# A change to a kernel

A Trainium2 kernel in raw Bass. Each change is traced through the code before it is run; then its result is given, and at the end why.

## The inputs

From the reference program:

~~~python
D_MODEL = 2048
BATCH = 1
SEQ = 256
DEPTH = 1
D_FF = 5632
A_HEADS = 8
A_HEAD_DIM = 128
Q_LORA = 512
KV_LORA = 256
IDX_HEADS = 16
IDX_DIM = 128
TOPK_MAX = 256
Q_BLOCK = 128
B_HEADS = 8
B_HEAD_DIM = 128
CONV_WIDTH = 4
CHUNK = 64
B_WIDTH = B_HEADS * B_HEAD_DIM
D_MIX = A_HEADS * A_HEAD_DIM + B_WIDTH
IN_SPLITS = (Q_LORA, KV_LORA, IDX_DIM, IDX_HEADS, B_WIDTH, B_WIDTH, B_WIDTH, B_WIDTH, B_HEADS, B_HEADS)
D_IN = sum(IN_SPLITS)
DEEPNORM_ALPHA = (2.0 * DEPTH) ** 0.25
DEEPNORM_BETA = (8.0 * DEPTH) ** -0.25
EPS = 1e-6
kernel_name = 'hybrid_dsa_gdn_macaron_block'
~~~

The reference program's inputs, by name, type and shape:

~~~text
x: float32 [1, 256, 2048]
ffn1_w_gate: float32 [1, 2048, 5632]
ffn1_w_up: float32 [1, 2048, 5632]
ffn1_w_down: float32 [1, 5632, 2048]
ln1_g: float32 [1, 2048]
ln1_b: float32 [1, 2048]
w_in: float32 [1, 2048, 5024]
q_norm_g: float32 [1, 512]
kv_norm_g: float32 [1, 256]
w_uq: float32 [1, 512, 8, 128]
w_uk: float32 [1, 8, 128, 256]
w_uv: float32 [1, 8, 256, 128]
w_q_idx: float32 [1, 512, 2048]
k_idx_ln_g: float32 [1, 128]
k_idx_ln_b: float32 [1, 128]
conv_w: float32 [1, 4, 3072]
a_log: float32 [1, 8]
dt_bias: float32 [1, 8]
o_norm_g: float32 [1, 128]
w_out: float32 [1, 2048, 2048]
ln2_g: float32 [1, 2048]
ln2_b: float32 [1, 2048]
ffn2_w_gate: float32 [1, 2048, 5632]
ffn2_w_up: float32 [1, 2048, 5632]
ffn2_w_down: float32 [1, 5632, 2048]
ln3_g: float32 [1, 2048]
ln3_b: float32 [1, 2048]
~~~

## The kernel

This version passes the check below. Parts that the changes do not touch are left out, as marked.

~~~python
from contextlib import ExitStack
import concourse.bass as bass
from concourse import mybir
ALU = mybir.AluOpType
ACT = mybir.ActivationFunctionType
F32 = mybir.dt.float32
F32R = mybir.dt.float32r
I32 = mybir.dt.int32
AX_X = mybir.AxisListType.X
P = 128
BANK = 512
EPS = 1e-6
ALPHA = 2.0 ** 0.25
UNIT_KT = 2
RAW_SLOTS = 8
SPLIT_SLOTS = 3
LEAD = 2
EDGES = 6
# ... lines 19 to 21 left out
KB = 1024
# ... lines 23 to 33 left out
class Stream:
# ... lines 35 to 50 left out
    def loaded(self, p, it, u):
        n = self.phases[p].units
        if u >= n:
            it, u = it + 1, u - n
# ... lines 55 to 57 left out
    def freed(self, p, it, u, slots):
        n = self.phases[p].units
        over = u >= n
        if over:
            it, u = it + 1, u - n
# ... lines 63 to 78 left out
def hybrid_block(nc, x, x_t, ffn1_w_gate, ffn1_w_up, ffn1_w_down, ln1_g, ln1_b, w_in, q_norm_g, kv_norm_g,
                 w_uq, w_uk, w_uv, w_q_idx, k_idx_ln_g, k_idx_ln_b, conv_w, a_log, dt_bias, o_norm_g,
                 w_out, ln2_g, ln2_b, ffn2_w_gate, ffn2_w_up, ffn2_w_down, ln3_g, ln3_b, out):
    T = x.shape[1] // P
# ... lines 83 to 88 left out
    AH, AD = w_uq.shape[2], w_uq.shape[3]
    ID = k_idx_ln_g.shape[1]
    IH = w_q_idx.shape[2] // ID
    BH = a_log.shape[1]
# ... lines 93 to 95 left out
    S = T * P
    RT = KR // P
    QT = QR // P
# ... lines 99 to 111 left out
    F1GU, F1D, WA, WZ, WB, WC, WQI, WUQ, WO, F2GU, F2D = range(11)
    QI_CHUNKS, UQ_CHUNKS, QU = IH * ID // BANK, AH * AD // BANK, QT // UNIT_KT
# ... lines 114 to 126 left out
    n0 = {F1GU: 0, F1D: 11, WA: 15, WZ: 16, WB: 17, WC: 23, WQI: 26, WUQ: 30, WO: 32, F2GU: 36, F2D: 47}
    n1 = {F1GU: 0, WA: 11, F2GU: 12}
    with ExitStack() as ctx:
# ... lines 130 to 162 left out
        cqT = mz("cqT", 90.5, [P, QT, 2, S], F32R)
# ... lines 164 to 172 left out
        aT = mz("aT", 82.5, [P, T, BH, P])
        aiT = mz("aiT", 16, [P, T, BH, P])
        yinv = mz("yinv", 32.5, [P, T, BH, P // 2])
        lev = mz("lev", 36.5, [P, T, BH, P // 2])
        xinv = mz("xinv", 40.5, [P, T, BH, P // 2])
        t1 = mz("t1", 8, [P, T, BH, P // 2])
        thz = mz("thz", 12, [P, 2, BANK])
        yfull = mz("yfull", 74.5, [P, T, BH, P])
        small = mz("small", 98.5, [P, 24, T, BH])
        qidxT = at("qidxT", base + 56 * KB, [P, IH, S])
        qT = at("qT", base + 72 * KB, [P, AH, S])
# ... lines 184 to 206 left out
        ident = at("ident", cz, [P, P])
# ... lines 208 to 228 left out
        acc0 = psum("acc0", [P, 2, BANK])
        acc1 = psum("acc1", [P, 2, BANK])
        tp = psum("tp", [P, 4, BANK])
# ... lines 232 to 238 left out
        sem = Sems()
        raw_loaded = [sem(f"raw_loaded{i}") for i in range(RAW_SLOTS)]
        hi_done, lo_done, unit_used = sem("hi_done"), sem("lo_done"), sem("unit_used")
        acc0a_done = sem("acc0a_done")
        acc0_free = [sem("acc0a_free"), sem("acc0b_free")]
# ... lines 244 to 247 left out
        def load_unit(sp, p, it, u, src):
            s = ring_place(u, st.phases[p].units, RAW_SLOTS)
            free = st.freed(p, it, u, RAW_SLOTS)
            if free is not None:
                wait(sp, lo_done, free)
            sp.dma_start(raw[:, s, :, 0:src.shape[2]], src).then_inc(raw_loaded[s], 16)
        def cut_width(p, it, u):
            ph = st.phases[p]
            return ph.width if u < ph.units or (isinstance(it, int) and it < ph.iters - 1) else BANK
        def split_place(p, it, u):
            n = st.phases[p].units
            if p in EXITS and isinstance(it, int) and it == st.phases[p].iters - 1:
                if u >= n:
                    s = u - n
                    last = [v for v in range(n - EDGES) if ring_place(v, n, SPLIT_SLOTS) == s]
                    return whi, wlo, s, st.index(p, it, last[-1] + 1 if last else 0)
                if u >= n - EDGES:
                    slot = u - n + EDGES
                    return edge_hi, edge_lo, slot, st.index(p, it, 0 if p == WO else EDGE_FREE + 2 * slot)
            if p in ENTRIES and isinstance(it, int) and it == 0:
                if SPLIT_SLOTS <= u < SPLIT_SLOTS + EDGES and u < n:
                    return edge_hi, edge_lo, u - SPLIT_SLOTS, st.index(p, it, u - SPLIT_SLOTS - EDGES + 1)
                if u < n:
                    s = ring_place(u, n, SPLIT_SLOTS)
                    last = [v for v in range(u) if ring_place(v, n, SPLIT_SLOTS) == s
                            and not SPLIT_SLOTS <= v < SPLIT_SLOTS + EDGES]
                    return whi, wlo, s, st.index(p, it, last[-1] + 1) if last else None
            return whi, wlo, ring_place(u % n, n, SPLIT_SLOTS), st.freed(p, it, u, SPLIT_SLOTS)
        def split_hi(act, p, it, u):
            n, w = st.phases[p].units, cut_width(p, it, u)
            hi, _, s, free = split_place(p, it, u)
            r = ring_place(u % n, n, RAW_SLOTS)
            act.wait_ge(raw_loaded[r], st.loaded(p, it, u))
            if free is not None:
                wait(act, unit_used, free)
            act.activation(hi[:, s, :, 0:w], raw[:, r, :, 0:w], ACT.Copy).then_inc(hi_done, 1)
        def split_lo(dve, p, it, u):
            n, w = st.phases[p].units, cut_width(p, it, u)
            hi, lo, s, _ = split_place(p, it, u)
            r = ring_place(u % n, n, RAW_SLOTS)
            dve.wait_ge(hi_done, st.index(p, it, u + 1))
            dve.tensor_tensor(lo[:, s, :, 0:w], raw[:, r, :, 0:w], hi[:, s, :, 0:w].bitcast(F32),
                              ALU.subtract).then_inc(lo_done, 1)
        def token_mm(pe, p, it, u, acc, half, stat, kt0, first, last):
            w_hi, w_lo, s, _ = split_place(p, it, u)
            width = st.phases[p].width
            o = acc[:, half, 0:width]
            for k in range(UNIT_KT):
                kt = kt0 + k
                hi = stat[:, kt, 0, half * P:half * P + P]
                lo = stat[:, kt, 1, half * P:half * P + P]
                pe.matmul(o, hi, w_hi[:, s, k, 0:width], start=first and k == 0, stop=False)
# ... lines 300 to 306 stand in the diff
            for half in range(2):
                if first and n_chunk is not None:
                    wait(pe, free[half], n_chunk)
                if moving == "w":
                    ins = token_mm(pe, p, it, u, acc, half, stat, kt0, first, last)
                else:
                    for c in range(2):
                        cols = slice((2 * half + c) * P, (2 * half + c) * P + P)
                        o = acc[:, half, c * S:c * S + S]
                        for k in range(UNIT_KT):
                            hi, lo = stat[:, kt0 + k, 0, :], stat[:, kt0 + k, 1, :]
                            end = last and k == UNIT_KT - 1
                            pe.matmul(o, whi[:, s, k, cols], hi, start=first and k == 0 and c == 0,
                                      stop=False, skip_group_check=True)
                            pe.matmul(o, whi[:, s, k, cols], lo, start=False, stop=False,
                                      skip_group_check=True)
                            ins = pe.matmul(o, wlo[:, s, k, cols], hi, start=False, stop=end,
# ... lines 324 to 329 stand in the diff
            for half in range(2):
                for u in range(n - by_tile, n):
                    if half == 0:
                        pe.wait_ge(lo_done, st.index(p, it, u + 1))
                    if half == 1 and entry and u >= n - 2:
                        tile_to_xT_pe(pe, entry, u - n + 2, 0)
                    ins = token_mm(pe, p, it, u, acc0, half, stat, 2 * u, u == 0, u == n - 1)
                    if half == 1:
                        ins.then_inc(unit_used, 1)
                if half == 0:
                    ins.then_inc(acc0a_done, 1)
# ... lines 341 to 344 left out
        def first_units_pe(pe):
            for v, (c, k) in enumerate(FIRST):
# ... lines 347 to 349 left out
                else:
                    if k > 0:
                        pe.wait_ge(sem("xT_lo"), k // 2 + 1)
                    unit_mm(pe, F1GU, 0, v, (acc0, acc1)[c], (acc0_free, acc1_free)[c], 0, "w", xT, 2 * k, k == 0,
                            k == KU - 1, acc0a_done if c == 0 else None)
        def quarter_of(e, q, t):
            return 2 * OUT_CHUNKS * (e - 1) + NORM_ORDER.index((q, t)) + 1
        def quarter_bank(q, t):
            return tp[:, NORM_ORDER.index((q, t)) % 4]
        def tile_to_xT_pe(pe, e, q, t):
# ... lines 360 to 364 left out
            for k in range(4):
                ins = pe.transpose(quarter_bank(q, t)[:, k * P:k * P + P],
                                   resid[:, t, (4 * q + k) * P:(4 * q + k + 1) * P], ident[:])
            ins.then_inc(sem("xT_ps"), 1)
        def tile_to_xT_act(act, e, q, t):
            act.wait_ge(sem("xT_ps"), quarter_of(e, q, t))
            act.activation(xT[:, 4 * q:4 * q + 4, 0, t * P:t * P + P],
                           quarter_bank(q, t).rearrange("p (k s) -> p k s", k=4), ACT.Copy).then_inc(sem("xT_hi"), 1)
        def tile_to_xT_dve(dve, e, q, t):
            dve.wait_ge(sem("xT_hi"), 4 + quarter_of(e, q, t))
            dve.tensor_tensor(xT[:, 4 * q:4 * q + 4, 1, t * P:t * P + P],
                              quarter_bank(q, t).rearrange("p (k s) -> p k s", k=4),
                              xT[:, 4 * q:4 * q + 4, 0, t * P:t * P + P].bitcast(F32),
                              ALU.subtract).then_inc(sem("xT_lo"), 1)
        ENTRY = [(c, k) for half_k in range(2) for c in range(2) for k in range(4 * half_k, 4 * half_k + 4)]
        def entry_units(pe, e, p):
            def half_unit(v, half):
# ... lines 382 to 384 left out
                if k == 0:
                    pe.wait_ge((acc0_free, acc1_free)[c][half], (n0, n1)[c][p])
# ... lines 387 to 389 left out
                elif c == 0 and k == KU - 1:
                    ins.then_inc(acc0a_done, 1)
# ... lines 392 to 455 left out
        def first_hi(act, kt, landed, done):
            act.wait_ge(landed, 16)
            act.activation(xT[:, kt, 0, :], x_raw[:, kt, :], ACT.Copy).then_inc(done, 1)
        def to_xT_act(act, q):
            if q == 0:
                first_hi(act, slice(0, UNIT_KT), sem("x_first"), sem("xT_hi_first"))
                split_first_hi(act)
                split_hi(act, F1GU, 0, 1)
                first_hi(act, slice(UNIT_KT, 4), sem("x_loaded0"), sem("xT_hi"))
                return
            first_hi(act, slice(4 * q, 4 * q + 4), sem(f"x_loaded{q}"), sem("xT_hi"))
# ... lines 467 to 470 left out
        def first_lo(dve, kt, hi, n, done):
            dve.wait_ge(hi, n)
            dve.tensor_tensor(xT[:, kt, 1, :], x_raw[:, kt, :], xT[:, kt, 0, :].bitcast(F32),
                              ALU.subtract).then_inc(done, 1)
        def to_xT_dve(dve, q):
            if q == 0:
                first_lo(dve, slice(0, UNIT_KT), sem("xT_hi_first"), 1, sem("xT_lo_first"))
                split_first_lo(dve)
                split_lo(dve, F1GU, 0, 1)
                first_lo(dve, slice(UNIT_KT, 4), sem("xT_hi"), 1, sem("xT_lo"))
                return
            first_lo(dve, slice(4 * q, 4 * q + 4), sem("xT_hi"), q + 1, sem("xT_lo"))
# ... lines 483 to 494 left out
        def norm_columns(dve, e, t, cols, done):
            dve.wait_ge(sem("ln_rstd"), T * e + t + 1)
            dve.wait_ge(sem("ln_gains"), 32 * (e + 1))
            dve.scalar_tensor_tensor(out=resid[:, t, cols], in0=resid[:, t, cols], scalar=mv[:, t, 0:1],
                                     in1=ln_g[:, cols], op0=ALU.subtract, op1=ALU.mult).then_inc(sem("ln_mid"), 1)
            dve.wait_ge(sem("ln_mid"), done)
# ... lines 501 to 526 left out
        def norm_gains(pool, g, b):
            for dst, src in ((ln_g, g), (ln_b, b)):
                pool.dma_start(dst[:], src.to_broadcast([P, D])).then_inc(sem("ln_gains"), 16)
# ... lines 530 to 539 left out
        def split_first_hi(act):
            for k, (landed, done) in enumerate(((sem("raw_first"), sem("first_split")), (raw_loaded[0], hi_done))):
                act.wait_ge(landed, 16)
                act.activation(whi[:, 0, k, :], raw[:, 0, k, :], ACT.Copy).then_inc(done, 1)
        def split_first_lo(dve):
            for k, (hi, done) in enumerate(((sem("first_split"), sem("first_split")), (hi_done, lo_done))):
                dve.wait_ge(hi, 1)
                dve.tensor_tensor(wlo[:, 0, k, :], raw[:, 0, k, :], whi[:, 0, k, :].bitcast(F32),
                                  ALU.subtract).then_inc(done, 1)
# ... lines 549 to 590 left out
        def hT_act(act, f, c):
            act.wait_ge(sem("hT_ps"), c + f * GATE_CHUNKS)
            act.activation(hT[:, bass.ds(4 * (c - 1), 4), 0, :], tp_pair(0), ACT.Copy).then_inc(sem("hT_hi"), 1)
# ... lines 594 to 598 left out
        def gate_times_up(dve, f, c):
            dve.wait_ge(unit_used, st.index(GU[f], c, 0))
            for t in range(T):
                dve.wait_ge(acc0_free[t], c + n0[GU[f]])
# ... lines 603 to 638 left out
        def ffn_act(act, f, last):
            def gate_up(c, prev):
# ... lines 641 to 643 left out
                for u in range(LEAD if prev or f == 0 else ENTRY_SPLITS, 2 * KU + LEAD):
# ... lines 645 to 649 left out
                    if u == gate_read:
# ... lines 651 to 653 left out
                        act.activation(gated[:], acc0[:], ACT.Tanh, scale=0.5).then_inc(sem("tanh_gate"), 1)
# ... lines 655 to 666 left out
        def resid_add(dve, p, c, scale, in_phase, t):
            cols = bass.ds(c * BANK, BANK)
            if t == 0:
                dve.wait_ge(acc0a_done, c + (n0[p] + 1))
            else:
                dve.wait_ge(unit_used, st.index(p, c, in_phase))
            dve.scalar_tensor_tensor(out=resid[:, t, cols], in0=acc0[:, t], scalar=scale,
                                     in1=resid[:, t, cols], op0=ALU.mult, op1=ALU.add)\
               .then_inc(acc0_free[t], 1)
        def resid_stats(dve, p, c, t):
            dve.wait_ge(acc0_free[t], c + (n0[p] + 1))
# ... lines 678 to 685 left out
        def into_resid(dve, p, c, scale, in_phase):
            split_lo(dve, p, c, in_phase)
            resid_add(dve, p, c, scale, in_phase, 0)
            split_lo(dve, p, c, in_phase + 1)
# ... lines 690 to 692 left out
        def ffn_dve(dve, f, last):
            def gate_up(c, prev):
# ... lines 695 to 699 left out
                for u in range(LEAD if prev or f == 0 else ENTRY_SPLITS, 2 * KU + LEAD):
                    split_lo(dve, GU[f], c, u)
# ... lines 702 to 705 left out
                    if u == gate_read:
                        dve.wait_ge(sem("tanh_gate"), c + (f * GATE_CHUNKS + 1))
                        for t in range(T):
                            dve.scalar_tensor_tensor(out=gated[:, t], in0=gated[:, t], scalar=1.0, in1=acc0[:, t],
                                                     op0=ALU.add, op1=ALU.mult).then_inc(acc0_free[t], 1)
# ... lines 711 to 713 left out
            def down(c, tail, lead):
                if tail:
                    gate_times_up(dve, f, GATE_CHUNKS)
                for u in range(LEAD, DOWN_U + lead):
                    split_lo(dve, DN[f], c, u)
# ... lines 719 to 729 left out
            down(OUT_CHUNKS - 1, False, 0 if last else SPLIT_SLOTS)
        NEG = -1e30
        SOFTMAX = [(0, slice(0, AH)), (1, slice(0, AH // 2)), (1, slice(AH // 2, AH))]
        EXPS = (AH, AH + AH // 2, 2 * AH)
        CAUSAL_FILL, TAKEN = -3e38, -3.3e38
        G8 = BH // 2
        GROUPS = [(t, hh) for t in range(T) for hh in range(2)]
        SQ_ORDER = [(i, t, hh) for i in (1, 0) for t, hh in GROUPS]
        SQ_GROUPS = len(SQ_ORDER)
        LEVELS = 5
        ITEMS = 3 * T * LEVELS + 2 * T
# ... lines 741 to 746 stand in the diff
        def sm(name):
            return small[:, NAMES.index(name)]
        def two(name):
            i = NAMES.index(name)
            return small[:, i:i + 2].rearrange("p a t h -> p (a t h)")
        def sm_group(name, t, hh):
# ... lines 753 to 757 left out
        def heads8(bank):
            return bank.rearrange("p (h c) -> p h c", h=BH)
# ... lines 760 to 765 left out
        def token_bank(g):
            return acc1[:, g % 2]
        def v_bank(n):
            return tp[:, n % 2]
        def sum_bank(n):
# ... lines 771 to 790 stand in the diff
                load_unit(sp, WA, 0, v, in_v[:, 2 * k:2 * k + 2, c * A_W:(c + 1) * A_W])
            for p, iters, width, col0 in ((WZ, 1, C_W, A_COLS + 3 * BW + C_ITERS * C_W),
                                          (WB, B_ITERS, BANK, A_COLS), (WC, C_ITERS, C_W, A_COLS + 3 * BW)):
                with sp.Fori(0, iters) as c:
                    for u in range(KU):
# ... lines 796 to 798 left out
            for p, view, chunks in ((WQI, qi_v, QI_CHUNKS), (WUQ, uq_v, UQ_CHUNKS)):
                for j in range(chunks):
                    for u in range(QU):
                        load_unit(sp, p, 0, j * QU + u, view[:, 2 * u:2 * u + 2, j * BANK:(j + 1) * BANK])
# ... lines 803 to 806 left out
        def mixer_pool(pool):
            pool.wait_ge(unit_used, st.index(WA, 0, 0))
            for dst, src, n in ((cq_g, q_norm_g, QR), (ckv_g, kv_norm_g, KR), (ki_g, k_idx_ln_g, ID),
                                (ki_b, k_idx_ln_b, ID)):
                pool.dma_start(dst[:], src.to_broadcast([P, n])).then_inc(sem("latent_gains"), 16)
            for dst, src, n in ((alog, a_log, BH), (dtb, dt_bias, BH), (og, o_norm_g, BD)):
                pool.dma_start(dst[:], src.to_broadcast([P, n])).then_inc(sem("delta_gains"), 16)
# ... lines 814 to 872 left out
            for lvl in range(1, LEVELS + 1):
                for t in range(T):
                    if lvl == 1:
                        pool.wait_ge(sem("kk_m"), 4 * (t + 1))
                    elif lvl == 2 and t == 0:
                        pool.wait_ge(sem("y_zero"), 1)
                        pool.wait_ge(sem("t1_ps"), 1)
                    else:
                        pool.wait_ge(sem("t1_ps"), T * (lvl - 2) + t + 1)
                    pool.tensor_tensor(lev[:, t], aT[:, t, :, 0:HALF],
                                       pair_quarter[:, lvl].unsqueeze(1).to_broadcast([P, BH, HALF]), ALU.mult)\
                        .then_inc(sem("lev"), 1)
                if lvl == 1:
                    pool.wait_ge(unit_used, st.index(WQI, 0, 0))
                    pool.dma_start(wuk[:], w_uk.rearrange("(t r) h d -> r t h d", r=P)).then_inc(sem("wuk"), 16)
                    pool.wait_ge(sem("qk_m"), 4)
                    pool.wait_ge(sem("lev"), T)
                    pool.memset(yfull[LOWER, :, :, 0:HALF], 0.0).then_inc(sem("y_zero"), 1)
# ... lines 891 to 934 left out
        def mixer_act(act):
            def read_tile(p, c, units, dst, t, col0=0):
                if t == 0:
                    act.wait_ge(acc0a_done, c + (n0[p] + 1))
# ... lines 939 to 941 left out
                act.activation(dst[:, t, bass.ds(c * w + col0, w)], acc0[:, t, 0:w], ACT.Copy)\
                   .then_inc(acc0_free[t], 1)
            def read_latents(c, t):
                act.wait_ge(unit_used, st.index(WA, 0, (KU + 4, 2 * KU)[c]))
                act.activation(lat[:, t, c * A_W:c * A_W + A_W], (acc0, acc1)[c][:, t, 0:A_W], ACT.Copy)\
                   .then_inc((acc0_free, acc1_free)[c][t], 1)
# ... lines 948 to 957 left out
            def latent_squares(t):
                act.wait_ge(acc0_free[t], n0[WZ])
# ... lines 960 to 975 left out
            def qkv_chunk(c, prev):
# ... lines 977 to 986 left out
                for half in range(2):
                    if half == 0:
                        act.wait_ge(acc0a_done, c + (n0[WB] + 1))
                    else:
                        act.wait_ge(unit_used, st.index(WB, c, KU))
                    act.activation(xs[:, 2 * half:2 * half + 2, TAPS - 1:], halves(acc0[:, half]), ACT.Copy)\
                       .then_inc(acc0_free[half], 1)
# ... lines 994 to 998 left out
            def square_group(g):
# ... lines 1000 to 1002 left out
                if g < 4:
                    act.activation(group(ktok, *GROUPS[g]), heads4(token_bank(g)), ACT.Copy).then_inc(sem("ktok"), 1)
            for c in range(C_ITERS):
                for u in range(LEAD, KU + LEAD):
                    i = c * KU + u
                    split_hi(act, WC, c, u)
                    if i == 2:
                        act.wait_ge(sem("lat_ps"), 1)
                        act.activation(cqT[:, :, 0, :], tp_pair(0), ACT.Copy).then_inc(sem("cqT_hi"), 1)
                    if i == 3:
                        act.activation(ckvT[:], halves(tp[:, 2]), ACT.Copy).then_inc(sem("latT"), 1)
                        act.activation(kidxT[:], tp[:, 3, 0:S], ACT.Copy).then_inc(sem("latT"), 1)
# ... lines 1015 to 1020 left out
                    if i == 10:
                        act.wait_ge(sem("cum_ps"), 1)
                        for n, name in enumerate(("eg", "ekd")):
                            act.activation(sm(name).rearrange("p t h -> p (t h)"), tp[:, 3, 16 * n:16 * n + 16],
# ... lines 1025 to 1030 left out
                    if 13 <= i < 17:
                        n = i - 13
                        act.wait_ge(sem("v_ps"), n + 1)
                        act.activation(group(vb, *GROUPS[n]), heads4(v_bank(n)), ACT.Copy).then_inc(sem("vtok"), 1)
# ... lines 1035 to 1037 left out
                        act.activation(group(dT, *GROUPS[n]), group(dT, *GROUPS[n]), ACT.Exp).then_inc(sem("dT"), 1)
                    if 17 <= i < 21:
                        n = i - 17
                        act.wait_ge(sem("kbT_ps"), n + 1)
                        wait(act, sem("kk_ps"), n - 1)
                        act.activation(kbT[:, n % 2], heads4(kbT_bank(n)), ACT.Copy).then_inc(sem("kbT"), 1)
# ... lines 1044 to 1079 stand in the diff
                    wait(act, sem("z"), w - 2)
                    act.activation(thz[:, w % 2], zab[:, t, cols], ACT.Tanh, scale=0.5).then_inc(sem("thz"), 1)
            for i in range(SCORE_ITEMS):
                n = (i % T + 1) * P
                act.wait_ge(sem("score_ps"), i + 1)
                if i >= 4:
                    act.wait_ge(sem("score_acc"), 4 * (i // T - 2) + i % T + 3)
                act.activation(relu[:, i % 4, :, 0:n], score_bank(i)[:, :, 0:n], ACT.Relu).then_inc(sem("relu"), 1)
            for pair in range(AH // 2):
                act.wait_ge(sem("kT_ps"), pair + 1)
                act.activation(kT[:, 2 * pair:2 * pair + 2, :], kT_bank(pair), ACT.Copy).then_inc(sem("kT"), 1)
            split_hi(act, WO, 0, LEAD)
            def exps(i, some=slice(0, AH)):
                t, heads = SOFTMAX[i]
                act.wait_ge(sem("att_nmax"), i + 1)
                prob = (prob0, prob1)[t]
                for h in range(*heads.indices(AH))[some]:
                    act.activation(prob[:, h], prob[:, h], ACT.Exp, scale=A_SCALE, bias=nmax[:, t, h:h + 1],
                                   accum_out=psumm[:, t, h:h + 1]).then_inc(sem("prob_exp"), 1)
            def four(name, done, b, dst, acc, scale=1.0):
                act.wait_ge(sem(name + "_ps"), done)
                act.activation(dst[:, 4 * b:4 * b + 4, :], heads4(acc[:, b]), ACT.Copy, scale=scale)\
                   .then_inc(sem(name), 1)
            def values(t):
                act.wait_ge(sem("vatt_ps"), t + 1)
                act.activation(vatt[:, t], all_heads((acc1, acc0)[t]), ACT.Copy).then_inc(sem("vatt"), 1)
            values(0)
            exps(0, slice(0, 3))
# ... lines 1108 to 1110 left out
            exps(0, slice(3, AH))
# ... lines 1112 to 1115 left out
            act.activation(o_first[:], all_heads(acc0), ACT.Copy).then_inc(sem("o_out"), 1)
# ... lines 1117 to 1122 left out
            act.activation(pT0[:, :, 0:P], tp[:, 0:2].rearrange("p b (h q) -> p (b h) q", h=4), ACT.Copy)\
               .then_inc(sem("pT_part0"), 1)
            act.wait_ge(sem("oq_ps"), 1)
            act.activation(o_state[:], all_heads(acc0), ACT.Copy).then_inc(sem("o_out"), 1)
            def second_keys(i):
                act.wait_ge(sem("pT_ps"), i + 1)
                act.activation(pT1[:, SOFTMAX[i][1]], heads4(pT_bank(i, 1)), ACT.Copy).then_inc(sem(f"pT_part{i}"), 1)
            second_keys(1)
            act.wait_ge(sem("o1_ps"), 1)
            act.activation(o_second[:], all_heads(acc1), ACT.Copy).then_inc(sem("o_out"), 1)
            second_keys(2)
            def oT_hi(h):
                act.wait_ge(sem("oT_ps"), h + 1)
                act.activation(xT[:, h, 0, :], o_bank(h), ACT.Copy).then_inc(sem("oT_hi"), 1)
# ... lines 1137 to 1163 left out
        def mixer_dve(dve):
# ... lines 1165 to 1168 left out
            def key_stats():
                for t in range(T):
                    dve.wait_ge(acc0_free[t], n0[WZ])
# ... lines 1172 to 1179 left out
            def latent_norms(t):
                dve.wait_ge(sem("lat_rs"), 4)
                dve.wait_ge(sem("latent_gains"), 64)
                dve.scalar_tensor_tensor(out=lat[:, t, key], in0=lat[:, t, key], scalar=kmv[:, t, 0:1],
                                         in1=ki_g[:], op0=ALU.subtract, op1=ALU.mult).then_inc(sem("k_mid"), 1)
# ... lines 1185 to 1196 left out
            def conv(c, half, steps):
                dve.wait_ge(acc0_free[half], c + (n0[WB] + 1))
                for step in steps:
                    tap = TAPS - 1 - step
                    for j in (2 * half, 2 * half + 1):
                        dst = qkvT[:, bass.ds(4 * c + j, 1), :].rearrange("p a s -> p (a s)")
# ... lines 1203 to 1215 left out
            def gate_inputs():
                for t in range(T):
                    dve.wait_ge(acc0_free[t], n0[WB])
# ... lines 1219 to 1255 left out
            def decay_differences(n):
# ... lines 1257 to 1259 left out
                for k in range(G8):
                    h = G8 * hh + k
                    dve.scalar_tensor_tensor(out=dT[:, t, h], in0=sum_bank(n)[:, k * P:k * P + P],
                                             scalar=sm("lk")[:, t, h:h + 1], in1=not_ahead[:],
                                             op0=ALU.subtract, op1=ALU.add).then_inc(sem("dT_diff"), 1)
# ... lines 1265 to 1275 left out
            def kk_times_decay(n):
# ... lines 1277 to 1279 left out
                for rows, cols in ((UPPER, slice(0, P)), (LOWER, LOWER)):
                    heads = slice(G8 * hh, G8 * hh + G8)
                    dve.tensor_tensor(aT[rows, t, heads, 0:cols.stop - cols.start], heads4(v_bank(n))[rows, :, cols],
                                      dT[rows, t, heads, cols], ALU.mult).then_inc(sem("kk_m"), 1)
            def qk_times_decay(n):
                t, hh = GROUPS[n]
                dve.wait_ge(sem("qk_ps"), n + 1)
                dve.wait_ge(sem("dT"), n + 1)
                dve.tensor_tensor(group(aiT, t, hh), heads4(sum_bank(n)), group(dT, t, hh), ALU.mult)\
                   .then_inc(sem("qk_m"), 1)
            def y_first(t):
                dve.wait_ge(sem("kk_m"), 4 * (t + 1))
                dve.tensor_tensor(yinv[:, t], aT[:, t, :, 0:HALF],
                                  pair_quarter[:, 0].unsqueeze(1).to_broadcast([P, BH, HALF]), ALU.mult)\
                   .then_inc(sem("pairs"), 1)
                dve.wait_ge(sem("pairs"), t + 1)
                dve.tensor_tensor(yinv[:, t], ident_quarter[:].unsqueeze(1).to_broadcast([P, BH, HALF]),
                                  yinv[:, t], ALU.subtract).then_inc(sem("y0"), 1)
            dve.wait_ge(sem("masks"), MASKS)
            for c in range(C_ITERS):
                for u in range(LEAD, KU + LEAD):
                    i = c * KU + u
                    split_lo(dve, WC, c, u)
# ... lines 1303 to 1306 left out
                    if i == 4:
                        dve.wait_ge(sem("cqT_hi"), 1)
                        dve.tensor_tensor(cqT[:, :, 1, :], tp_pair(0), cqT[:, :, 0, :].bitcast(F32), ALU.subtract)\
# ... lines 1310 to 1319 left out
                    if i == 11:
                        dve.wait_ge(sem("decays"), 2)
                        dve.tensor_copy(sm("gc").rearrange("p t h -> p (t h)"), tp[:, 3, 0:T * BH])\
# ... lines 1323 to 1332 left out
                    if 19 <= i < 23:
                        kk_times_decay(i - 19)
                    if i in (23, 25):
                        y_first((i - 23) // 2)
                    if i == 24:
# ... lines 1338 to 1348 stand in the diff
                        if lvl < LEVELS:
                            dve.tensor_tensor(yinv[:, t], yinv[:, t], heads8(y_bank(t)), ALU.subtract)\
# ... lines 1351 to 1363 stand in the diff
                    if w < 6:
                        dve.wait_ge(sem("thz"), i + 1)
                        dve.scalar_tensor_tensor(out=zab[:, t, cols], in0=thz[:, (i + 1) % 2], scalar=1.0,
                                                 in1=zab[:, t, cols], op0=ALU.add, op1=ALU.mult)\
                           .then_inc(sem("z"), 1)
# ... lines 1369 to 1374 left out
            for pair in range(SCORE_ITEMS // T):
                for hh in range(2):
                    for t in range(T):
                        i, n, h = T * pair + t, (t + 1) * P, 2 * pair + hh
                        dve.wait_ge(sem("relu"), i + 1)
                        src, dst, w = relu[:, i % 4, hh, 0:n], score[:, t, 0:n], widx[:, t, h:h + 1]
                        if h == 0:
                            dve.tensor_scalar(dst, src, w, None, ALU.mult).then_inc(sem("score_acc"), 1)
                        else:
                            dve.wait_ge(sem("score_acc"), T * (h - 1) + t + 1)
                            dve.scalar_tensor_tensor(out=dst, in0=src, scalar=w, in1=dst, op0=ALU.mult, op1=ALU.add)\
# ... lines 1386 to 1404 left out
            for t in range(T):
                n = (t + 1) * P
                dve.wait_ge(sem("sel_raw"), t + 1)
                dve.tensor_scalar(sel[:, t, 0:n], sel[:, t, 0:n], 1.0, -NEG, ALU.subtract, ALU.mult)\
                   .then_inc(sem("sel_raw"), 1)
            def logits(t, heads):
                n = (t + 1) * P
                for h in heads:
# ... lines 1413 to 1416 left out
                                             op0=ALU.mult, op1=ALU.add).then_inc(sem("att_z"), 1)
            def select(i):
                t, heads = SOFTMAX[i]
                n, m = (t + 1) * P, heads.stop - heads.start
                prob = (prob0, prob1)[t][:, heads]
# ... lines 1422 to 1431 stand in the diff
                t, heads = SOFTMAX[i]
                n, m = (t + 1) * P, heads.stop - heads.start
                prob = (prob0, prob1)[t][:, heads]
                dve.wait_ge(sem("prob_exp"), EXPS[i])
                dve.reciprocal(pinv[:, t, heads], psumm[:, t, heads]).then_inc(sem("pinv"), 1)
                dve.wait_ge(sem("pinv"), i + 1)
                dve.tensor_tensor(prob, prob, pinv[:, t, heads].unsqueeze(2).to_broadcast([P, m, n]), ALU.mult)\
# ... lines 1439 to 1442 left out
            split_lo(dve, WO, 0, LEAD)
# ... lines 1444 to 1446 left out
            for b in range(2):
                dve.wait_ge(sem("nkcd_ps"), b + 1)
                dve.tensor_scalar(nkcdT[:, 4 * b:4 * b + 4, :], heads4(acc0[:, b]), -1.0, None, ALU.mult)\
# ... lines 1450 to 1472 left out
            def oT_lo(h):
                dve.wait_ge(sem("oT_hi"), h + 1)
                dve.tensor_tensor(xT[:, h, 1, :], o_bank(h), xT[:, h, 0, :].bitcast(F32), ALU.subtract)\
# ... lines 1476 to 1501 left out
            for q in range(2):
                split_lo(dve, WO, 0, 4 + q)
                dve.wait_ge(sem("y_hi"), q + 1)
                rows = xT[:, AH + 4 * q:AH + 4 * q + 4, :, :]
# ... lines 1506 to 1517 left out
        def mixer_pe(pe):
# ... lines 1519 to 1551 left out
            def v_tokens(n):
# ... lines 1553 to 1557 left out
                for k in range(G8):
                    ins = pe.transpose(v_bank(n)[:, k * P:k * P + P], vT_of(G8 * hh + k, t), ident[:])
# ... lines 1560 to 1570 left out
            def kb_transposed(n):
# ... lines 1572 to 1575 left out
                for k in range(G8):
                    ins = pe.transpose(kbT_bank(n)[:, k * P:k * P + P], kb[:, n % 2, k], ident[:])
# ... lines 1578 to 1588 left out
            def qk_mm(n):
# ... lines 1590 to 1592 left out
                wait(pe, sem("qk_m"), n - 1)
                for k in range(G8):
                    h = G8 * hh + k
                    ins = pe.matmul(sum_bank(n)[:, k * P:k * P + P], kT_of(h, t), qT_of(h, t), start=True, stop=True)
                ins.then_inc(sem("qk_ps"), 1)
            def cols64(h):
                return slice(h * HALF, h * HALF + HALF)
            def x_first(t):
                pe.wait_ge(sem("y0"), t + 1)
# ... lines 1602 to 1628 stand in the diff
                            ins = pe.matmul(y_bank(t)[rows, cols64(h)], t1[rows, t, h], yinv[rows, t, h],
                                            start=True, stop=True)
                    else:
                        ins = pe.matmul(y_bank(t)[UPPER, cols64(h)], t1[LOWER, t, h], yfull[LOWER, t, h, LOWER],
                                        start=True, stop=True)
# ... lines 1634 to 1646 stand in the diff
                unit_mm(pe, WC, c, u, acc0, acc0_free, c + n0[WC], "w", xT, 2 * u, u == 0, u == KU - 1, acc0a_done)
                if i < 2:
                    token_major(i)
                if 4 <= i < 2 + SQ_GROUPS:
                    token_major(i - 2)
                if i == 6:
# ... lines 1653 to 1657 left out
                if 14 <= i < 18:
                    kb_transposed(i - 14)
                if 16 <= i < 20:
                    kk_mm(i - 16)
                if 18 <= i < 22:
                    qk_mm(i - 18)
# ... lines 1664 to 1677 stand in the diff
                    pe.wait_ge(sem("qk_m"), 4)
                if i == 2:
                    pe.wait_ge(sem("y_up"), y_ups(LEVELS + 1, T - 1))
                wait(pe, sem("relu"), i - 3)
                for hh in range(2):
                    h = 2 * (i // T) + hh
                    ins = pe.matmul(score_bank(i)[:, hh, 0:n], qidxT[:, h, t * P:t * P + P], kidxT[:, 0:n],
# ... lines 1685 to 1687 left out
            for half in range(2):
                pe.wait_ge(acc0_free[half], n0[WO])
            for pair in range(AH // 2):
                for j in range(2):
                    for r in range(RT):
                        ins = pe.matmul(kT_bank(pair)[:, j, :], wuk[:, r, 2 * pair + j, :], ckvT[:, r, :],
# ... lines 1694 to 1696 left out
            for t in (1, 0):
                n = (t + 1) * P
                for h in range(AH):
                    pe.wait_ge(sem("kT"), h // 2 + 1)
                    ins = pe.matmul((att_first, att_second)[t](h)[:, 0:n], qT[:, h, t * P:t * P + P], kT[:, h, 0:n],
# ... lines 1702 to 1705 left out
            for t in range(T):
                if t == 1:
                    pe.wait_ge(sem("att_z"), AH)
                for b in range(2):
                    for r in range(RT):
                        ins = pe.matmul((acc1, acc0)[t][:, b], ckvT[:, r, t * P:t * P + P], wuv[:, 4 * b:4 * b + 4, r, :],
                                        start=r == 0, stop=r == RT - 1)
                ins.then_inc(sem("vatt_ps"), 1)
            def head_cols(h):
                return slice((h % 4) * P, (h % 4) * P + P)
            def pT_transposes(i):
# ... lines 1717 to 1719 left out
                for k, h in enumerate(range(*SOFTMAX[i][1].indices(AH))):
                    if i == 0:
                        ins = pe.transpose(tp[:, k // 4, head_cols(k)], prob0[:, h, :], ident[:])
                    else:
                        pe.transpose(pT_bank(i, 0)[:, head_cols(k)], prob1[:, h, 0:P], ident[:])
                        ins = pe.transpose(pT_bank(i, 1)[:, head_cols(k)], prob1[:, h, P:S], ident[:])
# ... lines 1726 to 1804 left out
        def _(sp):
            def load_x_tiles(kt, landed):
                sp.dma_start(x_raw[:, kt, :], x_t[:, kt, :]).then_inc(landed, 16)
            def load_x(q):
                load_x_tiles(slice(UNIT_KT if q == 0 else 4 * q, 4 * q + 4), sem(f"x_loaded{q}"))
            load_x_tiles(slice(0, UNIT_KT), sem("x_first"))
# ... lines 1811 to 1822 left out
        def _(pool):
            pool.memset(ident[:], 1.0).then_inc(sem("ident"), 1)
            pool.memset(half_neg[:], -0.5).then_inc(sem("ident"), 1)
            pool.wait_ge(sem("ident"), 2)
            pool.affine_select(out=ident[:], in_=ident[:], compare_op=ALU.is_equal, fill=0.0, base=0,
                               pattern=[[-1, P]], channel_multiplier=1).then_inc(sem("ident"), 1)
# ... lines 1829 to 1848 left out
        def _(pe):
            pe.wait_ge(sem("ident"), 3)
# ... lines 1851 to 1879 left out
~~~

## The check

Each version is built for the chip and then run in the instruction-level simulator with its race detector on. The run must end, and the outputs must be finite and agree with the reference within bounds. A version can fail by a data race, a semaphore race, a deadlock, NaN or inf, wrong values, a read of memory that it has not written, or a refusal by the build. The simulator fills memory that was never written with NaN and refuses most reads of bytes that still belong to an earlier tile. The race detector takes semaphore waits and drains, with what follows from them, as order. Queue order serves between TensorE's matmuls and transposes, except in the row-tile case below; on another engine it does not order a compute instruction's write after an earlier compute instruction's read, whatever the distance. It also counts as data races, when nothing orders them, two engines on one PSUM bank and 32-partition quadrant, reads included; two matmuls from different row tiles of one tiling mode into one bank and quadrant; and two Pool instructions in which different Q7 cores both read or both write the same 16 partitions, the cores being counted from each operand's start partition. A wait on an engine's compute instruction covers its earlier compute instructions. Most reads of SBUF or PSUM bytes last written under another tensor's name are refused, padding included.

## Change 1, to the kernel above

~~~diff
--- before.py
+++ after.py
@@ -300,7 +300,8 @@
                 pe.matmul(o, hi, w_lo[:, s, k, 0:width], start=False, stop=False)
                 ins = pe.matmul(o, lo, w_hi[:, s, k, 0:width], start=False, stop=last and k == UNIT_KT - 1)
             return ins
-        def unit_mm(pe, p, it, u, acc, free, n_chunk, moving, stat, kt0, first, last, a_done=None):
+        def unit_mm(pe, p, it, u, acc, free, n_chunk, moving, stat, kt0, first, last, a_done=None,
+                    behind_half=None):
             n = st.phases[p].units
             s = ring_place(u, n, SPLIT_SLOTS)
             pe.wait_ge(lo_done, st.index(p, it, u + 1))
@@ -324,6 +325,8 @@
                                             skip_group_check=True)
                 if half == 0 and last and a_done is not None:
                     ins.then_inc(a_done, 1)
+                if half == 0 and behind_half is not None:
+                    behind_half(0)
             ins.then_inc(unit_used, 1)
         def exit_units(pe, p, stat, by_tile, entry):
             n, it = st.phases[p].units, st.phases[p].iters - 1
@@ -741,6 +744,7 @@
         HALF = P // 2
         UPPER, LOWER = slice(0, HALF), slice(HALF, P)
         QUARTERS = (UPPER, LOWER)
+        CROSSED = BH // 2
         NAMES = ["xa", "ax", "spl", "sp", "beta", "tb", "g", "eg", "ekd", "gc", "rq", "rk",
                  "c1", "c2", "c3", "vbs", "qs", "qs2", "sso", "ro", "co", "lq", "lk"]
         assert len(NAMES) <= 24
@@ -771,20 +775,32 @@
             return tp[:, 2 + n % 2]
         def kbT_bank(n):
             return acc1[:, n % 2]
-        def x_bank(t):
+        def x_at(t, rows, h):
+            return tp[rows, 2 * t + h // CROSSED, (h % CROSSED) * HALF:(h % CROSSED) * HALF + HALF]
+        def x_all(t, rows):
+            return tp[rows, 2 * t:2 * t + 2, 0:CROSSED * HALF].rearrange("p b (h c) -> p b h c", h=CROSSED)
+        def by_bank(heads):
+            return heads.rearrange("p (b h) c -> p b h c", b=2)
+        def y_bank(t):
             return acc1[:, t]
-        def y_bank(t):
-            return tp[:, t]
         def item(m):
             return m // (3 * T) + 1, (m // T) % 3, m % T
         def latent_stage(w):
             return (WQI, w) if w < QI_CHUNKS * QU else (WUQ, w - QI_CHUNKS * QU)
         LATENT_UNITS = (QI_CHUNKS + UQ_CHUNKS) * QU
-        def items_behind(w):
-            return range(*{1: (0, 6), 3: (6, 12), 5: (12, 18), 7: (18, 24), 8: (24, 28), 9: (28, 32), 10: (32, 34)}.get(w, (0, 0)))
+        def items_behind(w, half):
+            pair = 2 * w + half - 3
+            return range(T * pair, T * pair + T) if 0 <= pair < ITEMS // T else ()
         def y_ups(lvl, t):
             done = T * (lvl - 1) + t + 1
-            return done + (t + 1 if lvl == LEVELS else T if lvl > LEVELS else 0)
+            return done + 3 * (t + 1 if lvl == LEVELS else T if lvl > LEVELS else 0)
+        def across(rows):
+            return LOWER if rows is UPPER else UPPER
+        def quarter_pairs():
+            for k in range(CROSSED):
+                for h, crossed in ((k, False), (CROSSED + k, True)):
+                    for rows in QUARTERS:
+                        yield h, rows, across(rows) if crossed else rows
         def mixer_loads(sp):
             in_v = w_in[0].rearrange("(k p) n -> p k n", p=P)
             for v, (c, k) in enumerate(ENTRY):
@@ -1044,36 +1060,42 @@
                     if u >= KU:
                         read_tile(WC, c, KU, zab, u - KU)
             def x_first(t):
+                last = slice(CROSSED, BH)
+                act.wait_ge(sem("y0"), t + 1)
+                act.wait_ge(sem("qk_ps"), 4)
+                act.activation(t1[:, t, last], yinv[:, t, last], ACT.Copy).then_inc(sem("x0"), 1)
                 act.wait_ge(sem("x0_ps"), t + 1)
-                act.activation(xinv[:, t], heads8(x_bank(t)), ACT.Copy).then_inc(sem("x0"), 1)
+                act.activation(xinv[:, t], heads8(y_bank(t)), ACT.Copy).then_inc(sem("x0"), 1)
+                act.wait_ge(sem("x0"), 2 * t + 1)
+                for rows in QUARTERS:
+                    act.activation(yinv[across(rows), t, last], t1[rows, t, last], ACT.Copy).then_inc(sem("y_cross"), 1)
             x_first(0)
             for w in range(LATENT_UNITS):
                 p, u = latent_stage(w)
-                if w % 2 == 0:
-                    split_hi(act, p, 0, u + LEAD)
-                if u % QU == QU - 1:
-                    j, dst = u // QU, (qidxT if p == WQI else qT)
-                    for half in range(2):
+                split_hi(act, p, 0, u + LEAD)
+                if w == 0:
+                    x_first(1)
+                for half in range(2):
+                    if u % QU == QU - 1:
+                        j, dst = u // QU, (qidxT if p == WQI else qT)
                         if half == 0:
                             act.wait_ge(acc0a_done, n0[p] + j + 1)
                         else:
                             act.wait_ge(unit_used, st.index(p, 0, u + 1))
                         act.activation(dst[:, 4 * j + 2 * half:4 * j + 2 * half + 2, :], halves(acc0[:, half]),
                                        ACT.Copy).then_inc(acc0_free[half], 1)
-                if w == 0:
-                    x_first(1)
-                for m in items_behind(w):
-                    lvl, kind, t = item(m)
-                    if kind == 0:
-                        act.wait_ge(sem("t1_ps"), T * (lvl - 1) + t + 1)
-                        rows = slice(0, P) if lvl <= LEVELS else LOWER
-                        act.activation(t1[rows, t], heads8(x_bank(t)[rows]), ACT.Copy).then_inc(sem("t1"), 1)
-                    if kind == 2:
-                        act.wait_ge(sem("x_ps"), T * (lvl - 1) + t + 1)
-                        rows = slice(0, P) if lvl < LEVELS else UPPER
-                        act.activation(xinv[rows, t], heads8(x_bank(t)[rows]), ACT.Copy).then_inc(sem("x_up"), 1)
-                if w % 2:
-                    split_hi(act, p, 0, u + LEAD)
+                    for m in items_behind(w, half):
+                        lvl, kind, t = item(m)
+                        if kind == 0:
+                            act.wait_ge(sem("t1_ps"), T * (lvl - 1) + t + 1)
+                            if lvl == 1:
+                                act.wait_ge(sem("y_cross"), 2 * t + 2)
+                            rows = slice(0, P) if lvl <= LEVELS else LOWER
+                            act.activation(by_bank(t1[rows, t]), x_all(t, rows), ACT.Copy).then_inc(sem("t1"), 1)
+                        if kind == 2:
+                            act.wait_ge(sem("x_ps"), T * (lvl - 1) + t + 1)
+                            rows = slice(0, P) if lvl < LEVELS else UPPER
+                            act.activation(by_bank(xinv[rows, t]), x_all(t, rows), ACT.Copy).then_inc(sem("x_up"), 1)
                 if 1 <= w < 5:
                     t, cols = (w - 1) // 2, slice(BANK * ((w - 1) % 2), BANK * ((w - 1) % 2) + BANK)
                     act.wait_ge(acc0_free[t], n0[WQI])
@@ -1338,11 +1360,10 @@
                         qk_times_decay(2)
             for w in range(LATENT_UNITS):
                 p, u = latent_stage(w)
-                if w % 2 == 0:
-                    split_lo(dve, p, 0, u + LEAD)
+                split_lo(dve, p, 0, u + LEAD)
                 if w == 0:
                     qk_times_decay(3)
-                for m in items_behind(w):
+                for m in (*items_behind(w, 0), *items_behind(w, 1)):
                     lvl, kind, t = item(m)
                     if kind == 1:
                         dve.wait_ge(sem("y_ps"), T * (lvl - 1) + t + 1)
@@ -1351,13 +1372,13 @@
                                .then_inc(sem("y_up"), 1)
                         elif lvl == LEVELS:
                             for rows in QUARTERS:
-                                dve.tensor_tensor(yfull[rows, t, :, rows], yinv[rows, t], heads8(y_bank(t)[rows]),
-                                                  ALU.subtract).then_inc(sem("y_up"), 1)
+                                for heads, to in ((slice(0, CROSSED), rows), (slice(CROSSED, BH), across(rows))):
+                                    dve.tensor_tensor(yfull[to, t, heads, to], yinv[rows, t, heads],
+                                                      heads8(y_bank(t)[rows])[:, heads],
+                                                      ALU.subtract).then_inc(sem("y_up"), 1)
                         else:
                             dve.tensor_scalar(yfull[UPPER, t, :, LOWER], heads8(y_bank(t)[UPPER]), -1.0, None,
                                               ALU.mult).then_inc(sem("y_up"), 1)
-                if w % 2:
-                    split_lo(dve, p, 0, u + LEAD)
                 if 2 <= w < 10:
                     i = (w - 2) % 4
                     t, cols = i // 2, slice(BANK * (i % 2), BANK * (i % 2) + BANK)
@@ -1422,10 +1443,10 @@
                 dve.wait_ge(sem("sel"), T)
                 dve.wait_ge(sem("att_z"), AH * t + heads.stop)
                 dve.tensor_tensor(prob, prob, sel[:, t, 0:n].unsqueeze(1).to_broadcast([P, m, n]), ALU.add)\
-                   .then_inc(sem("att_sel"), 1)
-                dve.wait_ge(sem("att_sel"), i + 1)
+                   .then_inc(sem("att_max"), 1)
+                dve.wait_ge(sem("att_max"), 2 * i + 1)
                 dve.reduce_max(amax[:, t, heads], prob, AX_X).then_inc(sem("att_max"), 1)
-                dve.wait_ge(sem("att_max"), i + 1)
+                dve.wait_ge(sem("att_max"), 2 * i + 2)
                 dve.tensor_scalar(nmax[:, t, heads], amax[:, t, heads], -A_SCALE, None, ALU.mult)\
                    .then_inc(sem("att_nmax"), 1)
             def normalise(i):
@@ -1602,27 +1623,29 @@
                 pe.wait_ge(sem("kbT"), 4)
                 for h in range(BH):
                     for rows in QUARTERS:
-                        ins = pe.matmul(x_bank(t)[rows, cols64(h)], yinv[rows, t, h], ident[rows, rows],
+                        ins = pe.matmul(y_bank(t)[rows, cols64(h)], yinv[rows, t, h], ident[rows, rows],
                                         start=True, stop=True)
                 ins.then_inc(sem("x0_ps"), 1)
             def t1_mm(lvl, t):
                 if lvl <= LEVELS:
                     pe.wait_ge(sem("lev"), T * (lvl - 1) + t + 1)
                 if lvl == 1:
-                    pe.wait_ge(sem("x0"), t + 1)
+                    pe.wait_ge(sem("x0"), 2 * t + 2)
+                    pe.wait_ge(sem("qk_m"), 4)
                 else:
                     pe.wait_ge(sem("x_up"), T * (lvl - 2) + t + 1)
-                for h in range(BH):
-                    if lvl <= LEVELS:
-                        for rows in QUARTERS:
-                            ins = pe.matmul(x_bank(t)[rows, cols64(h)], lev[rows, t, h], xinv[rows, t, h],
-                                            start=True, stop=True)
-                    else:
-                        ins = pe.matmul(x_bank(t)[LOWER, cols64(h)], aT[UPPER, t, h, LOWER], xinv[UPPER, t, h],
+                if lvl <= LEVELS:
+                    for h, rows, to in quarter_pairs():
+                        ins = pe.matmul(x_at(t, to, h), lev[rows, t, h], xinv[rows, t, h], start=True, stop=True)
+                else:
+                    for h in range(BH):
+                        ins = pe.matmul(x_at(t, LOWER, h), aT[UPPER, t, h, LOWER], xinv[UPPER, t, h],
                                         start=True, stop=True)
                 ins.then_inc(sem("t1_ps"), 1)
             def y_mm(lvl, t):
                 pe.wait_ge(sem("t1"), T * (lvl - 1) + t + 1)
+                if lvl == 1:
+                    pe.wait_ge(sem("y_cross"), 2 * t + 2)
                 for h in range(BH):
                     if lvl <= LEVELS:
                         for rows in QUARTERS:
@@ -1634,13 +1657,12 @@
                 ins.then_inc(sem("y_ps"), 1)
             def x_mm(lvl, t):
                 pe.wait_ge(sem("y_up"), y_ups(lvl, t))
-                for h in range(BH):
-                    if lvl < LEVELS:
-                        for rows in QUARTERS:
-                            ins = pe.matmul(x_bank(t)[rows, cols64(h)], yinv[rows, t, h], ident[rows, rows],
-                                            start=True, stop=True)
-                    else:
-                        ins = pe.transpose(x_bank(t)[UPPER, cols64(h)], yfull[UPPER, t, h, UPPER], ident[UPPER, UPPER])
+                if lvl < LEVELS:
+                    for h, rows, to in quarter_pairs():
+                        ins = pe.matmul(x_at(t, to, h), yinv[rows, t, h], ident[rows, rows], start=True, stop=True)
+                else:
+                    for h in range(BH):
+                        ins = pe.transpose(x_at(t, UPPER, h), yfull[UPPER, t, h, UPPER], ident[UPPER, UPPER])
                 ins.then_inc(sem("x_ps"), 1)
             for i in range(C_ITERS * KU):
                 c, u = i // KU, i % KU
@@ -1664,14 +1686,15 @@
             x_first(0)
             for w in range(LATENT_UNITS):
                 p, u = latent_stage(w)
-                j = u // QU
-                unit_mm(pe, p, 0, u, acc0, acc0_free, n0[p] + j, "x", cqT, 2 * (u % QU), u % QU == 0, u % QU == QU - 1,
-                        acc0a_done)
+                def inversion(half):
+                    for m in items_behind(w, half):
+                        lvl, kind, t = item(m)
+                        (t1_mm, y_mm, x_mm)[kind](lvl, t)
+                unit_mm(pe, p, 0, u, acc0, acc0_free, n0[p] + u // QU, "x", cqT, 2 * (u % QU), u % QU == 0,
+                        u % QU == QU - 1, acc0a_done, inversion)
                 if w == 0:
                     x_first(1)
-                for m in items_behind(w):
-                    lvl, kind, t = item(m)
-                    (t1_mm, y_mm, x_mm)[kind](lvl, t)
+                inversion(1)
             for i in range(SCORE_ITEMS):
                 t, n = i % T, (i % T + 1) * P
                 if i == 0:
~~~

### Trace

1. The hunks in order:
 - `unit_mm` gains `behind_half`, called after half 0.
 - `CROSSED = 4` is added.
 - `x_at`/`x_all` place x in all four `tp` banks (2t, 2t+1), and `y_bank` moves to `acc1[:, t]`. `items_behind(w, half)`, `y_ups`, `across` and `quarter_pairs` are new or altered.
 - ACT `x_first` gains copies through `t1` and a half swap of `yinv` with semaphore `y_cross`. The ACT latent loop is reordered.
 - The DVE loop moves `split_lo` first, and level 5 makes four `yfull` writes per tile.
 - `att_sel` merges into `att_max`.
 - PE `x_first`, `t1_mm`, `y_mm`, `x_mm` and the latent loop follow.

2. `behind_half(0)` runs after `ins.then_inc(a_done, 1)`. Does the later `ins.then_inc(unit_used, 1)` land on a wrong instruction? `ins` is local and half 1 reassigns it, so the increment stays on the last half-1 matmul. The interleaved matmuls use `tp` and `acc1`, not the open `acc0` bank, so their start flags clear nothing there.

3. Item schedule: `pair = 2 * w + half - 3`, ITEMS = 34, so 17 pairs. (w=1, half=1) gives items 0,1; (2,0) gives 2,3; (9,1) gives pair 16, items 32,33. (1,0) gives pair -1 and (10,0) gives pair 17, both empty. LATENT_UNITS = (4+2)·2 = 12, so every item runs.

4. Layout, to test the values. For heads 4..7, `yinv` is swapped between halves and `xinv` is normal.
 - `t1_mm` reads `lev[rows]` and `xinv[rows]` (both normal) and writes `to = across(rows)`, so `t1` is swapped.
 - `y_mm` multiplies swapped `t1[rows]` by swapped `yinv[rows]` into `y_bank[rows]`, also swapped, and the subtraction from `yinv` agrees.
 - `x_mm` below level 5 moves from `rows` to `to`, so `xinv` returns to normal.
 - Level 5 writes `yfull[to, t, heads, to]` with `to = across(rows)` for the swapped heads, so `yfull` is normal. Level 6 uses plain layouts.
 The mathematics is kept.

5. `y_up` counts: levels 1..4 give 2 each, 8 in all. At level 5, t=0 adds 4 (12) and t=1 adds 4 (16); `y_ups(5,0)` = 9+3 = 12 and `y_ups(5,1)` = 10+6 = 16. Level 6: `y_ups(6,1)` = 12+6 = 18 = 16+2. All match.

6. Row tiles: do two of them meet in one bank and quadrant? `quarter_pairs` yields heads k with `to = rows` in bank 2t, and heads 4+k with `to = across(rows)` in bank 2t+1. In bank 2t, UPPER output comes only from the upper row tile; in 2t+1, only from the lower one. The Trainium skill's PSUM page makes different row tiles in one bank and quadrant collide, and these do not share one.
 At level 5, `x_mm` transposes from UPPER into UPPER of bank 2t+1, last written by the lower row tile. `y_up` lies between, and it follows `y_ps`, `t1` and `t1_ps`. At level 6, UPPER goes to LOWER after the `x_up` wait. `y_mm(6)` puts a lower row tile into `acc1` UPPER after `y_up(5)`, which `x_mm(5)` awaited.

7. First use of the `tp` banks: `v_bank` and `sum_bank` hold kk and qk until DVE reads them. `t1_mm(1, t)` waits `qk_m` 4, DVE's last of these reads, which covers the earlier kk reads. ACT's earlier reads of `tp` are covered by its `x0` wait. For `acc1`, `x_first` keeps `pe.wait_ge(sem("kbT"), 4)`.

8. `x_first` on ACT: `x0` goes to 1 (copy) and 2 (xinv) for t=0, then 3 and 4. The wait `2 * t + 1` is the copy's value, so `yinv` is read before the swap overwrites it. `x0_ps` t+1 shows PE has finished reading `yinv`. PE waits `x0` 2t+2 and `y_cross` 2t+2 (2, then 4, two increments each). The level-1 rewrite of `t1` waits `y_cross`, so the swap's reads of `t1` are complete. DVE's first change to `yinv` follows `y_ps`, which is behind `y_cross`.

9. `t1` is now written earlier: 4 KiB at offset 8. Could it still hold another live tensor? The added `act.wait_ge(sem("qk_ps"), 4)` covers every PE read up to the last qk matmul, which in PE order follows the kk and token work. What the left-out allocations place there cannot be checked; the wait fits the keys being there. Every `t1` byte read by the swap (heads 4..7) was just written under its own name.

10. Deadlock? PE pair k needs pair k-1 from ACT or DVE.
 - (w,0) needs (w-1,1): ACT in iteration w-1 needs only PE work already issued before unit w.
 - (w,1) needs (w,0): ACT in iteration w first does `split_hi` of unit w+2, whose slot (3 slots) needs at most unit w used, then the half-0 read on `acc0a_done`, already raised before `behind_half`.
 - The ACT half-1 read waits for unit w, and comes after items (w,0), which PE posted before half 1.
 - For even w, PE half 1 needs `acc0_free[1]` from ACT in w-1. It follows items (w-1,0) only, posted earlier.
 - DVE in w=2 needs `thz` 1, made at the end of ACT w=1.
 - `x_first(0)` on ACT needs `qk_ps` 4 from PE i=21, which needs `qk_m` 2, well before.
 - `x_first(1)` needs PE after unit 0, whose splits are already made.
 The queues advance.

11. Reuse inside the levels: `t1_mm(l)` overwrites x banks after `x_up(l-1)`. `x_mm(l)` overwrites them after `y_up`, behind `t1`. `y_mm(l)` overwrites `acc1` after PE waited `y_up(l-1)`. Pool's `lev` waits on `t1_ps` are unchanged in count.

12. After the loop, `score_bank` is left out; `wait(pe, sem("relu"), i - 3)` shows a four-deep rotation. `y_mm(6)` waited `t1` for both tiles, so ACT's reads of all `tp` banks are already ordered before any score. `acc1`'s last DVE read is awaited at i == 2; the `qk_m` wait at i == 0 points to `tp` banks there.

13. `att_max`: per i, 2i+1 after the add and 2i+2 after the max; for i = 2 these are 5 and 6. All are raised and awaited on DVE in order, and `exps` uses `att_nmax`. No printed line still names `att_sel`.

14. Operands: `x_all` is [rows, 2, 4, 64] and `by_bank` gives the same shape. Swaps move 64 partitions between starts 0 and 64, and the DVE level-5 writes take one SBUF and one PSUM input, fp32. Nothing printed is illegal.

15. Weighing: no fault emerges. The riskiest new access is the early `t1` write, closed by `qk_ps` 4; second is the crossed `tp` writing, closed by the bank per crossing and `qk_m` 4. Residual doubt lies in left-out lines naming fixed counts or regions. The forecast is a pass.

Verdict before the run: it passes the check (chance of passing: 83 in 100).

### Result

The version passed the check.

## Why change 1 passed

A near version failed with a data race:

~~~text
RaceCondition: Single-core race (core 0)
WRITE(t1_90) without proper synchronization with prior op READ(t1_90) which is Activation instruction #475, but this WRITE is only synchronized with Activation instructions through #474.
Prior Instruction I-2094 : ACT Activation wait:S[s_x0]>=3 out=[dt.float32@yinv_87_set+66304:[[1024, 64], [1, 256]]] in=[dt.float32@t1_90_set+768:[[1024, 64], [1, 256]], 0, 1, 0] func=ActivationFunctionType.Copy  update:S[s_y_cross]++1
[cut]
~~~

From that version to this one:

~~~diff
--- before.py
+++ after.py
@@ -1089,4 +1089,6 @@
                         if kind == 0:
                             act.wait_ge(sem("t1_ps"), T * (lvl - 1) + t + 1)
+                            if lvl == 1:
+                                act.wait_ge(sem("y_cross"), 2 * t + 2)
                             rows = slice(0, P) if lvl <= LEVELS else LOWER
                             act.activation(by_bank(t1[rows, t]), x_all(t, rows), ACT.Copy).then_inc(sem("t1"), 1)
~~~

The easiest place to break is ACT's reuse of `t1`. `x_first` stages heads 4 to 7 of `yinv` there, the swap reads them back with `act.activation(yinv[across(rows), t, last], t1[rows, t, last], ...)`, and level 1 then overwrites `t1[rows, t]`. Both instructions are ACT's, and the check's stated rule is that queue order there does not order a write after an earlier read.

`act.wait_ge(sem("y_cross"), 2 * t + 2)` supplies the order: the two swaps per tile raise `y_cross` to 2, then 4.

The near version lacks only that wait. Its message names the read at `t1_90_set+768`, waiting `s_x0` at 3: tile 1 (512) plus head 4 (256), upper rows. The write is covered only through #474, likely the `xinv` copy that raises `x0` to 4, because `t1_mm(1, 1)` waits just `2 * t + 2` = 4 before it raises `t1_ps`. PE's own `y_cross` wait stands in `y_mm`, which comes after this write. Tile 0 was likely covered there already: its swaps precede tile 1's `x0` increments, which ACT itself awaits at 3.

On a chip. No chip run of this version is shown, and a pass in the simulator leaves that open.

The trace in hindsight. Step 8 decided it: "The level-1 rewrite of `t1` waits `y_cross`, so the swap's reads of `t1` are complete." The near run confirms that this wait is needed. The recounts hold: 17 pairs, `y_ups` of 12, 16 and 18, `x0` to 4, `y_cross` to 4, `att_max` to 6.

Step 15 ranked the early `t1` write behind `qk_ps` as riskiest; the near run points to the `t1` rewrite that step 8 had closed. Steps 7, 9, 10 and 12 rested partly on left-out lines (earlier bank users, the memory at `t1`'s offset, ring placement, `score_bank`). The pass settles these for the simulator.

To carry over. When a buffer is borrowed as staging for a copy and later rewritten by the same ScalarE queue, check for a semaphore raised by the reading instruction itself or by a later ScalarE compute instruction and awaited before the rewrite, or for an explicit drain between the two; a count raised just before that read does not cover it.
